# A change to a kernel

A Trainium2 kernel in Tile. Each change is traced through the code before it is run; then its result is given, and at the end why.

## The inputs

From the reference program:

~~~python
D_MODEL = 1024
BATCH = 1
SEQ = 256
DEPTH = 1
SSM_GROUP = 16
SSM_STATE = 64
SSM_WIDTH = D_MODEL // 2
SSM_GROUPS = SSM_WIDTH // SSM_GROUP
HEAD_DIM = 64
N_HEADS = D_MODEL // HEAD_DIM
N_KV = N_HEADS // 4
HPG = N_HEADS // N_KV
ATTN_WIDTH = N_HEADS * HEAD_DIM
KV_WIDTH = N_KV * HEAD_DIM
CMP_BLOCK = 32
CMP_STRIDE = 16
CMP_HIDDEN = 4 * HEAD_DIM
SLC_BLOCK = 64
SLC_TOPK = 16
WINDOW = 512
Q_CHUNK = 64
FORCED_SCORE = 1e4
IN_WIDTH = ATTN_WIDTH + 6 * KV_WIDTH + 3 * N_HEADS + SSM_WIDTH + 2 * D_MODEL
N_GROUPS = 4
EXP_PER_GROUP = 8
N_EXPERTS = N_GROUPS * EXP_PER_GROUP
TOPK_IN_GROUP = 2
D_EXPERT = D_MODEL // 4
MOE_BLOCK = 128
EPS = 1e-6
NEG = -1e30
kernel_name = "hybrid_s5_nsa_hmoe_adaln"
~~~

The reference program's inputs, by name, type and shape:

~~~text
x: float32 [1, 256, 1024]
c: float32 [1, 1024]
ada_w: float32 [1, 1024, 6144]
ada_b: float32 [1, 6144]
norm1_g: float32 [1, 1024]
w_in: float32 [1, 1024, 5168]
ssm_lam_re: float32 [1, 32, 64]
ssm_lam_im: float32 [1, 32, 64]
ssm_log_dt: float32 [1, 32]
ssm_b_re: float32 [1, 32, 64, 16]
ssm_b_im: float32 [1, 32, 64, 16]
ssm_c_re: float32 [1, 32, 16, 64]
ssm_c_im: float32 [1, 32, 16, 64]
ssm_d: float32 [1, 32, 16]
ssm_w_glu: float32 [1, 512, 512]
ssm_w_o: float32 [1, 512, 1024]
nsa_cmp_pos: float32 [1, 2, 32, 64]
nsa_cmp_w1: float32 [1, 2, 2048, 256]
nsa_cmp_w2: float32 [1, 2, 256, 64]
nsa_w_o: float32 [1, 1024, 1024]
w_out: float32 [1, 1024, 1024]
norm2_g: float32 [1, 1024]
moe_w_group: float32 [1, 1024, 4]
moe_b_group: float32 [1, 4]
moe_w_expert: float32 [1, 1024, 32]
moe_b_expert: float32 [1, 32]
moe_w_gate: float32 [1, 32, 1024, 256]
moe_w_up: float32 [1, 32, 1024, 256]
moe_w_down: float32 [1, 32, 256, 1024]
final_g: float32 [1024]
~~~

## The kernel

This version passes the check below. Parts that the changes do not touch are left out, as marked.

~~~python
import math
from contextlib import ExitStack, nullcontext
import concourse.bass as bass
import concourse.tile as tile
from concourse import mybir
from concourse.bass import ds
from concourse._compat import with_exitstack
F32 = mybir.dt.float32
F32R = mybir.dt.float32r
BF16 = mybir.dt.bfloat16
AF = mybir.ActivationFunctionType
ALU = mybir.AluOpType
AX = mybir.AxisListType
PSUM = bass.MemoryType.PSUM
L = 256
D = 1024
EPS = 1e-6
NEG = -1e30
PI = math.pi
MAGIC = 12582912.0
GELU_C = math.sqrt(2.0 / math.pi)
CAP = 64
NE = 32
NW = 4
BLOCKS = [(e, 2, 64) for e in range(0, NW, 2)] + [(e, 4, 32) for e in range(NW, NE, 4)]
NA, NE_, ND, NF, NG = 5, 1, 3, 5, 3
POOL_LO = (("vs", 0), ("vs", 1), ("q1", 0))
_PK = {}
# ... lines 29 to 36 left out
NPK = _n
# ... lines 38 to 40 left out
WIN = ["ks", "kw", "vs", "vw", "q0", "q1", "q2", "q3",
       "ga0", "gs0", "ga1", "gs1", "ga2", "gs2", "ga3", "gs3"]
@with_exitstack
def hybrid(ctx: ExitStack, tc: tile.TileContext, A, out, dbg=None, stop=None):
    nc = tc.nc
    V, S, G, T = nc.vector, nc.scalar, nc.gpsimd, nc.tensor
    if dbg is None:
        def dbg(name, ap):
            return None
    def f32(ap):
        return ap.bitcast(F32)
    cp = ctx.enter_context(tc.tile_pool(name="cp", bufs=1))
    ringA = ctx.enter_context(tc.tile_pool(name="ringA", bufs=NA))
    rings = [ringA]
    turn = [0]
    def set_rings(pools):
        rings[:] = pools
        turn[0] = 0
    def room(name, e, shape, pool=None):
        if pool is None:
            pool = rings[turn[0] % len(rings)]
            turn[0] += 1
        t = pool.tile([128, 2048], F32, name=f"{name}{e}", tag="w")
        n = 1
        for s_ in shape:
            n *= s_
        v = t[:, :n]
        return v.rearrange("p (a b) -> p a b", a=shape[0]) if len(shape) == 2 else v
    class Late:
        def __init__(self, tag_):
            self.tag_ = tag_
        def tile(self, shape, dt, name, tag):
            return proj.tile(shape, dt, name=name, tag=self.tag_)
    def load(src, shape, name, pool=None):
        v = room(name, "", shape, pool)
        nc.sync.dma_start(v, src)
        return v
    prs = ctx.enter_context(ExitStack())
    proj = prs.enter_context(tc.tile_pool(name="proj", bufs=1))
    ssm_stack = ctx.enter_context(ExitStack())
    sp = ssm_stack.enter_context(tc.tile_pool(name="sp", bufs=1, side="right"))
    wps = ctx.enter_context(ExitStack())
    wp = wps.enter_context(tc.tile_pool(name="wp", bufs=1, side="right"))
    prep = ctx.enter_context(ExitStack())
    pp = prep.enter_context(tc.tile_pool(name="pp", bufs=1, side="right"))
    pas, pbs = ctx.enter_context(ExitStack()), ctx.enter_context(ExitStack())
    psa = pas.enter_context(tc.tile_pool(name="psa", bufs=1, space=PSUM, side="right"))
    psb = pbs.enter_context(tc.tile_pool(name="psb", bufs=1, space=PSUM))
    def bank(nm, tag):
        return (psa if tag in ("mm", "o") else psb).tile([128, 512], F32, name=nm, tag=tag, bufs={"mm": 2, "s": 3, "pt": 2, "o": 1}[tag])
    pk = cp.tile([128, NPK1], F32, name="pk")
    x = cp.tile([128, 2, D], F32, name="x")
    for b in range(2):
        nc.sync.dma_start(x[:, b], A["x"][b])
        if b == 0:
            nc.sync.dma_start(pk[:, 0:NPK0], A["pk"][:, 0:NPK0])
    pkb = pp.tile([128, 1024], F32, name="pkb")
    win = {}
    def load_win(nm):
        if nm not in win:
            win[nm] = load(A["win"][WIN.index(nm)], [8, 256], f"win_{nm}")
    ada1, slab = [], []
    for k in range(8):
        ada1.append(load(A["adat"][k], [8, 256], f"ada1_{k}"))
        if k == 1:
            nc.sync.dma_start(pkb, A["pk"][:, NPK1:NPK])
        if k == 6:
            nc.sync.dma_start(pk[:, NPK0:NPK1], A["pk"][:, NPK0:NPK1])
        if k % 2 == 0:
            two = room("slab", k, [2, 1024])
        nc.sync.dma_start(two[:, k % 2], A["w4"][k])
        slab.append(two[:, k % 2])
    rb = cp.tile([1, 36], F32, name="rb")
    nc.sync.dma_start(rb, A["rb"])
    def P(name):
        a, b = _PK[name]
        return pk[:, a:b] if b <= NPK1 else pkb[:, a - NPK1:b - NPK1]
    Vc = sp.tile([128, 16, 2, 160], F32, name="Vc")
    V.memset(Vc, 0.0)
    bw = pp.tile([128, 16, 2, 128], F32, name="bw")
    V.memset(bw, 0.0)
    ident = cp.tile([128, 128], F32, name="ident")
    G.memset(ident, 1.0)
    G.affine_select(out=ident, in_=ident, compare_op=ALU.is_equal, fill=0.0, base=0, pattern=[[-1, 128]], channel_multiplier=1)
    identb = cp.tile([128, 128], BF16, name="identb")
    V.tensor_copy(identb, ident)
    I32 = mybir.dt.int32
    itok = pp.tile([128, 128], I32, name="itok", tag="it")
    G.iota(itok, pattern=[[1, 4], [4, 32]], base=0, channel_multiplier=0)
    tk = pp.tile([128, 128], F32, name="tk")
    V.tensor_copy(tk, itok)
    iq = cp.tile([128, 1], I32, name="iq")
    G.iota(iq, pattern=[[0, 1]], base=0, channel_multiplier=4)
    tq = cp.tile([128, 1], F32, name="tq")
# ... lines 135 to 137 left out
    icmp = cp.tile([128, 16], I32, name="icmp")
    G.iota(icmp, pattern=[[16, 16]], base=31, channel_multiplier=0)
    cend = cp.tile([128, 16], F32, name="cend")
    V.tensor_copy(cend, icmp)
    mask0 = cp.tile([128, 272], BF16, name="mask0")
# ... lines 143 to 146 left out
    maskc1 = cp.tile([128, 16], BF16, name="maskc1")
    V.tensor_scalar(cend, cend, -128.0, None, op0=ALU.add)
    V.tensor_scalar(maskc1, cend, tq, NEG, op0=ALU.is_gt, op1=ALU.mult)
    V.memset(maskc1[:, 15:16], NEG)
    rowv = cp.tile([128, 1], F32, name="rowv")
    V.tensor_scalar(rowv, tq, 31.0, None, op0=ALU.is_ge)
    onesb = cp.tile([128, 128], BF16, name="onesb")
    V.memset(onesb, 1.0)
    ltri = cp.tile([128, 128], BF16, name="ltri")
    G.affine_select(out=ltri, in_=onesb, compare_op=ALU.is_gt, fill=0.0, base=0, pattern=[[1, 128]], channel_multiplier=-1)
    it1 = pp.tile([128, 256], I32, name="it1", tag="it")
    G.iota(it1, pattern=[[1, 256]], base=1, channel_multiplier=0)
    itok1 = cp.tile([128, 256], F32, name="itok1")
    V.tensor_copy(itok1, it1)
    desc = cp.tile([128, 8], F32, name="desc")
    V.tensor_scalar(desc, itok1[:, 0:8], -1.0, 9.0, op0=ALU.mult, op1=ALU.add)
    tok1 = cp.tile([128, 2, 2], F32, name="tok1")
    for b in range(2):
        V.tensor_scalar(tok1[:, b], tq.to_broadcast([128, 2]), 128.0 * b + 1.0, None, op0=ALU.add)
    def rsqrt1(o, last, part, pool, nm):
        v_ = pool.tile([128, 1], F32, name=nm + "v")
        h_ = pool.tile([128, 1], F32, name=nm + "h")
        t_ = pool.tile([128, 1], F32, name=nm + "t")
        V.tensor_scalar(v_, last, part, 1.0 / D, op0=ALU.add, op1=ALU.mult)
        V.tensor_scalar(h_, last, part, -0.5 / D, op0=ALU.add, op1=ALU.mult)
        V.tensor_scalar(o.bitcast(I32), v_.bitcast(I32), -0.5, 1597463007.0, op0=ALU.mult, op1=ALU.add)
        for _ in range(3):
            V.scalar_tensor_tensor(t_, o, h_, o, op0=ALU.mult, op1=ALU.mult)
            V.scalar_tensor_tensor(o, t_, 1.5, o, op0=ALU.add, op1=ALU.mult)
    mp = cp
    csb = mp.tile([128, 8, 32], F32, name="csb")
    ct = mp.tile([128, 8], F32, name="ct")
    S.activation(ct, P("c"), AF.Tanh, scale=0.5)
    V.tensor_scalar(ct, ct, 0.5, 0.5, op0=ALU.mult, op1=ALU.add)
    V.tensor_mul(ct, ct, P("c"))
    V.tensor_copy(csb, ct.unsqueeze(2).to_broadcast([128, 8, 32]))
    scr = sp.tile([128, 4480], F32, name="scr")
    xn = scr[:, 0:2048].rearrange("p (b d) -> p b d", b=2)
    xnT = scr[:, 2048:4096].rearrange("p (k t) -> p k t", k=8)
    ss = mp.tile([128, 2], F32, name="ss")
    rstd = mp.tile([128, 2], F32, name="rstd")
# ... lines 188 to 196 left out
    modT = mp.tile([128, 4, 8], F32, name="modT")
    Gm = mp.tile([128, 2, 8], F32, name="Gm")
    def mod_sum(slot, vec, k, tag):
        pm_k = bank(f"pm{vec}{k}", tag)
        for j in range(2):
            for t in range(4):
                T.matmul(pm_k[32 * t:32 * t + 32, 0:256], lhsT=csb[:, 2 * t + j], rhs=slot[:, 2 * t + j], start=j == 0, stop=j == 1, tile_position=(0, 32 * t))
        ms = (pp if vec == 0 else at).tile([128, 256], F32, name=f"msk{vec}{k}", tag=f"msk{vec}", bufs=2 - vec // 2)
        S.copy(ms, pm_k[:, 0:256])
        return pm_k, ms, vec, k
    def mod_end(pm_k, ms, vec, k):
        for v in range(2):
            T.transpose(pm_k[:, 256 + 128 * v:384 + 128 * v], ms[:, 128 * v:128 * v + 128], ident)
        mr = mp.tile([128, 2], F32, name=f"mr{vec}{k}", tag="mr", bufs=2)
        V.tensor_reduce(mr, pm_k[:, 256:512].rearrange("p (v t r) -> p v t r", v=2, t=4)[:, :, :, 0], axis=AX.X, op=ALU.add)
        V.tensor_add(modT[:, vec:vec + 2, k], mr, P("ada_b").rearrange("p (v k) -> p v k", k=8)[:, vec:vec + 2, k])
        V.scalar_tensor_tensor(Gm[:, vec // 2, k:k + 1], modT[:, vec + 1, k:k + 1], 1.0, P("n1g" if vec == 0 else "n2g")[:, k:k + 1], op0=ALU.add, op1=ALU.mult)
    hTh = proj.tile([128, 8, 256], F32R, name="hTh", tag="hTh")
    hTl = proj.tile([128, 8, 256], F32R, name="hTl", tag="hTl")
    whi = proj.tile([128, 2, 1024], F32R, name="whi", tag="whi")
    wlo = proj.tile([128, 2, 1024], F32R, name="wlo", tag="wlo")
    parts = [0]
    def halves():
        parts[0] += 1
        return whi[:, parts[0] % 2], wlo[:, parts[0] % 2]
    def flat(a_):
        return a_.rearrange("p m t -> p (m t)")
    def split(src, nm, npart=2):
# ... lines 225 to 237 left out
    def mm3(o, ah, al, bh, bl, start, stop):
        T.matmul(o, lhsT=ah, rhs=bh, start=start, stop=False)
        T.matmul(o, lhsT=ah, rhs=bl, start=False, stop=False)
        pe_last[0] = T.matmul(o, lhsT=al, rhs=bh, start=False, stop=stop)
    ADA = {"vc": 8, "ks": 9, "kw": 10, "vs": 11, "vw": 12, "ng": 13, "gs1": 14, "gs3": 15,
           "q0": 16, "gs0": 17, "q1": 18, "ga0": 19, "q2": 20, "ga1": 21, "q3": 22, "ga2": 23}
    SUM = {"ga0": 16, "q2": 17, "ga1": 18, "gs2": 19, "ga2": 20, "ga3": 21, "nwo1": 22, "nwo3": 23}
    def tick(nm):
        while mod_due:
            with tc.issue_after(pe_last[0].ins):
                mod_end(*mod_due.pop(0))
        if nm in ADA:
            with tc.issue_after((pool_last if ADA[nm] > 15 else pe_last)[0].ins):
                ada_next(ADA[nm])
        if nm in SUM:
            ada_sum(SUM[nm])
    def mmtile(nm):
        return psa.tile([128, 512], F32, name=nm, tag="mm", bufs=2)
    def proj_T(nm):
        load_win(nm)
        w = split(win[nm], nm)
        o = mmtile(f"pj_{nm}").rearrange("p (m t) -> p m t", m=2)
        for k in range(8):
            for m in range(2):
                c = slice(128 * m, 128 * m + 128)
                mm3(o[:, m], w[k][0][:, c], w[k][1][:, c], hTh[:, k], hTl[:, k], k + m == 0, k + m == 8)
        tick(nm if nm != "q0" else "")
        return o
    def proj_N(nm):
        load_win(nm)
        w = split(win[nm], nm)
        o = mmtile(f"pj_{nm}").rearrange("p (m t) -> p m t", m=2)
        for k in range(8):
            for b in range(2):
                sl = slice(128 * b, 128 * b + 128)
                h_, l_ = hTh[:, k, sl], hTl[:, k, sl]
                mm3(o[:, b], h_, l_, w[k][0], w[k][1], k + b == 0, k + b == 8)
        tick(nm)
        return o
    onesc = cp.tile([128, 128], F32, name="onesc")
    V.memset(onesc, 1.0)
    agr = {}
    def ada_next(sl):
# ... lines 281 to 287 left out
        a_ = agr[sl] = late.tile([128, 256], F32, name=f"agr{sl}", tag="agr", bufs=2)
# ... lines 289 to 299 left out
    def ada_sum(sl):
        with tc.issue_after(pe_last[0].ins):
            g = sl - 16
            pr_ = bank(f"prs{g}", "s")
            g_ = gb[g // 4][:, 256 * (g % 4):256 * (g % 4) + 256]
            T.matmul(pr_[:, 0:256], lhsT=onesc, rhs=agr[sl], start=True, stop=True)
            V.tensor_add(g_, g_, pr_[:, 0:256])
    U = scr[:, 3456:4480].rearrange("p (b g c) -> p b g c", b=2, g=16)
    o4 = [mmtile(f"pj_u{i}").rearrange("p (b n) -> p b n", b=2) for i in range(2)]
    o4 += [bank(f"pj_{nm}", tag).rearrange("p (m t) -> p m t", m=2) for nm, tag in (("kc", "o"), ("vc", "s"))]
    for k in range(8):
        mod_end(*mod_sum(ada1[k], 0, k, "s"))
        hf = pp.tile([128, 256], F32, name=f"hf{k}", tag="hf", bufs=2)
# ... lines 313 to 333 left out
    Wt = wp.tile([128, 16, 2, 128], F32, name="Wt")
    Tt = sp.tile([128, 16, 128], F32, name="Tt")
    Vt = Vc[:, :, :, 32:160]
    pows = sp.tile([128, 5, 2, 16], F32, name="pows")
    pwA = sp.tile([128, 8, 2, 16], F32, name="pwA")
    pwB = sp.tile([128, 8, 2, 16], F32, name="pwB")
    aS = sp.tile([128, 3, 2, 2, 16], F32, name="aS")
    def tiny(name):
        return pp.tile([128, 16], F32, name=name)
    dt_ = tiny("dt_")
    lrdt, mag, th, n_, r_, q_, sn, sh_, cs_ = (tiny(n) for n in ("lrdt", "mag", "th", "n_", "r_", "q_", "sn", "sh_", "cs_"))
    ebits = pp.tile([128, 16], mybir.dt.int32, name="ebits")
    def exp_(o, a_):
        V.tensor_scalar(r_, a_, -88.2, 88.2, op0=ALU.max, op1=ALU.min)
        V.tensor_scalar(n_, r_, 1.0 / math.log(2.0), MAGIC, op0=ALU.mult, op1=ALU.add)
        V.tensor_scalar(n_, n_, -MAGIC, None, op0=ALU.add)
        V.scalar_tensor_tensor(r_, n_, -0.693359375, r_, op0=ALU.mult, op1=ALU.add)
        V.scalar_tensor_tensor(r_, n_, 2.12194440e-4, r_, op0=ALU.mult, op1=ALU.add)
        S.activation(q_, r_, AF.Tanh, scale=0.5)
        V.tensor_scalar(ebits, n_, 127.0, 8388608.0, op0=ALU.add, op1=ALU.mult)
        V.tensor_scalar(r_, q_, -1.0, 1.0, op0=ALU.mult, op1=ALU.add)
        V.reciprocal(r_, r_)
        V.scalar_tensor_tensor(r_, q_, 1.0, r_, op0=ALU.add, op1=ALU.mult)
        V.tensor_mul(o, r_, ebits.bitcast(F32))
# ... lines 358 to 368 left out
    V.tensor_scalar(q_, r_, 0.25, None, op0=ALU.mult)
# ... lines 370 to 375 left out
        V.scalar_tensor_tensor(sn, sn, a_, sh_, op0=ALU.add, op1=ALU.mult)
        V.scalar_tensor_tensor(cs_, cs_, b_, sh_, op0=ALU.add, op1=ALU.mult)
    V.scalar_tensor_tensor(sn, sn, 1.0, q_, op0=ALU.add, op1=ALU.mult)
    V.scalar_tensor_tensor(cs_, cs_, -0.5, sh_, op0=ALU.add, op1=ALU.mult)
    V.tensor_scalar(cs_, cs_, 1.0, None, op0=ALU.add)
    for _ in range(2):
        V.tensor_mul(q_, sn, sn)
        V.scalar_tensor_tensor(sn, sn, 2.0, cs_, op0=ALU.mult, op1=ALU.mult)
# ... lines 384 to 388 left out
    def cmul2(ore, oim, ar, ai, br, bi, t1, t2, t3, t4):
        for e, o_, p_, q_, a_, b_ in ((G, ore, br, bi, t1, t2), (V, oim, bi, br, t3, t4)):
            e.tensor_mul(a_, ar, p_)
            e.tensor_mul(b_, ai, q_)
            (e.tensor_sub if e is G else e.tensor_add)(o_, a_, b_)
    def cmul(eng, ore, oim, ar, ai, br, bi, t1, t2):
        eng.tensor_mul(t1, ar, br)
        eng.tensor_mul(t2, ai, bi)
        eng.tensor_sub(ore, t1, t2)
        eng.tensor_mul(t1, ar, bi)
        eng.tensor_mul(t2, ai, br)
        eng.tensor_add(oim, t1, t2)
# ... lines 401 to 417 left out
    def bc(a):
        return a.unsqueeze(2).to_broadcast([128, 16, 16])
    def h3(a):
        return a.rearrange("p (g h) -> p g h", g=16)
    B0 = pp.tile([128, 16, 2, 32], F32, name="B0")
    G.memset(B0, 0.0)
    bcur = [[pp.tile([128, 16, 16], F32, name=f"b{r}{i}") for r in range(2)] for i in range(2)]
    gw = pp.tile([128, 2, 16, 16], F32, name="gw")
# ... lines 426 to 450 left out
    pk4 = pp.tile([128, 9, 2, 16], F32, name="pk4")
# ... lines 452 to 461 left out
    for i_ in range(3):
        if i_:
            sq, sq_ = pp.tile([128, 2, 16], F32, name=f"sq{i_}"), sq
# ... lines 465 to 469 left out
    sct = sp.tile([128, 2, 16, 8], F32, name="sct")
    sct2 = sp.tile([128, 2, 16, 8], F32, name="sct2")
    R = sp.tile([128, 3, 16, 9], F32, name="R")
# ... lines 473 to 495 left out
    skip = pp.tile([32, 16, 32], F32, name="skip")
# ... lines 497 to 509 left out
    adar = ctx.enter_context(tc.tile_pool(name="adar", bufs=1))
    adt = adar.tile([128, 2048], F32, name="adt", tag="w").rearrange("p (h t n) -> p h t n", h=2, t=4)
    ringE = ctx.enter_context(tc.tile_pool(name="ringE", bufs=NE_))
# ... lines 513 to 521 left out
    def sc8(a):
        return a.unsqueeze(3).to_broadcast([128, 2, 16, 8])
    sctv = [sp.tile([128, 2, 16, 8], F32, name=f"sctv{i}") for i in range(2)]
# ... lines 525 to 557 left out
    at = ap_.enter_context(tc.tile_pool(name="at", bufs=1))
    cmps = ctx.enter_context(ExitStack())
    cz = cmps.enter_context(tc.tile_pool(name="cz", bufs=1, side="right"))
    KV2 = cz.tile([128, 2, 4, 128], F32, name="KV2")
    for i, nm in enumerate(("kc", "vc")):
# ... lines 563 to 576 left out
    with tc.issue_after(kv_last.ins):
        for q in range(4):
            for jp in range(4):
                S.copy(Tt4[32 * jp:32 * jp + 32, q, :, 32 * jp:128], pst[32 * q:32 * q + 32, :, 0:128 - 32 * jp])
    def gelu2(o, ps_, tmp, tmp2, scale=None):
        S.activation(tmp, ps_, AF.Square)
        V.tensor_scalar(tmp, tmp, 0.044715, 1.0, op0=ALU.mult, op1=ALU.add)
        V.tensor_mul(tmp, tmp, ps_)
        S.activation(tmp2, tmp, AF.Tanh, scale=GELU_C)
        V.scalar_tensor_tensor(o, tmp2, 1.0, ps_, op0=ALU.add, op1=ALU.mult)
    KS = at.tile([128, 4, 528], F32R, name="KS")
    KL = at.tile([128, 4, 528], F32R, name="KL")
    for gp in range(2):
        G.memset(f32(KL[64 - 64 * gp:128 - 64 * gp].rearrange("p (m two) t -> p m two t", two=2)[:, :, gp]), 0.0)
    def keys(nm, offs):
        o = proj_T(nm)
        for gp in range(2):
            own = slice(64 * gp, 64 * gp + 64)
            for b in range(2):
                src = o[own, :, 128 * b:128 * b + 128]
                for hv in range(2):
                    hs = slice(64 * hv, 64 * hv + 64)
                    dst = KS[hs].rearrange("p (m two) t -> p m two t", two=2)[:, :, gp, offs[b]:offs[b] + 128]
                    (S.copy if hv == gp else V.tensor_copy)(dst, src)
                V.tensor_sub(KL[own].rearrange("p (m two) t -> p m two t", two=2)[:, :, gp, offs[b]:offs[b] + 128], src,
                             f32(KS[own].rearrange("p (m two) t -> p m two t", two=2)[:, :, gp, offs[b]:offs[b] + 128]))
    keys("ks", (128, 0))
    pc = psb.tile([128, 512], F32, name="pc", tag="pt", bufs=2)
    for n in range(4):
# ... lines 606 to 609 left out
        blk = cz.tile([128, 2, 4, 4, 16], F32, name=f"blk{n}", tag="blk", bufs=2)
# ... lines 611 to 619 left out
    ch = cz.tile([128, 256], F32, name="ch")
    ca = cz.tile([128, 256], F32, name="ca")
    cb = cz.tile([128, 256], F32, name="cb")
    gelu2(ch, pc[:, 0:256], ca, cb)
    pch = psb.tile([128, 512], F32, name="pch", tag="pt", bufs=2)
    for m in range(2):
        T.transpose(pch[:, 128 * m:128 * m + 128], ch[:, 128 * m:128 * m + 128], ident)
    hid = cz.tile([128, 2, 128], F32, name="hid")
    S.activation(hid, pch[:, 0:256], AF.Copy, scale=0.5)
    pkc = psb.tile([128, 512], F32, name="pkc", tag="pt", bufs=2)
# ... lines 630 to 639 left out
    vcn = at.tile([64, 64], F32, name="vcn")
    S.copy(vcn, pkc[0:64, 64:128])
    vcz = at.tile([64, 2, 4, 64], F32, name="vcz")
    bm = at.tile([64, 4], F32, name="bm")
    V.tensor_reduce(bm, ident[0:64, 0:64].rearrange("p (h n) -> p h n", n=16), axis=AX.X, op=ALU.add)
    rep = at.tile([64, 2, 2, 2, 16], F32, name="rep")
# ... lines 646 to 648 left out
    pvr = psb.tile([128, 512], F32, name="pvr", tag="pt", bufs=2)
# ... lines 650 to 658 left out
    vv = at.tile([128, 2, 2, 256], F32, name="vv")
    for i, nm in enumerate(("vs", "vw")):
# ... lines 661 to 668 left out
    ogs = at.tile([48, 256], F32, name="ogs")
# ... lines 670 to 672 left out
    gt = at.tile([128, 2, 48], F32, name="gt")
    V.tensor_copy(gt, og[:, 256:384].rearrange("p (b c) -> p b c", b=2)[:, :, 0:48])
    V.tensor_scalar(gt, gt, 0.5, 0.5, op0=ALU.mult, op1=ALU.add)
    dbg("gt", gt)
    dbg("KS", f32(KS))
    stp = ap_.enter_context(tc.tile_pool(name="stp", bufs=1))
    sys_ = ctx.enter_context(ExitStack())
    sy = sys_.enter_context(tc.tile_pool(name="sy", bufs=1, side="right"))
    yTh = stp.tile([128, 4, 256], F32R, name="yTh")
    yTl = stp.tile([128, 4, 256], F32R, name="yTl")
    y_last = [None]
    def outputs(o, hb, tl):
        for jj in range(4):
            for m in range(3):
                for q in range(4):
                    gp = 8 * hb + 4 * tl + q
                    dst = o[32 * q:32 * q + 32, tl].rearrange("p (b j c) -> p j b c", b=2, j=4)[:, jj]
                    if m == 0:
                        lw, rw = Tt[:, gp, 32 * jj:32 * jj + 32], U[:, :, gp]
                    else:
                        lw, rw = Vt[:, gp, m - 1, 32 * jj:32 * jj + 32], Ls[:, 0:8, m - 1, gp].rearrange("p k s -> p s k")
                    y_last[0] = T.matmul(dst, lhsT=lw, rhs=rw, start=m == 0, stop=m == 2, tile_position=(0, 32 * q))
    for hb in range(2):
# ... lines 696 to 698 left out
        of = o.rearrange("p m t -> p (m t)")
        ya = sy.tile([128, 512], F32, name=f"ya{hb}", tag="ya")
        yb = sy.tile([128, 512], F32, name=f"yb{hb}", tag="yb")
# ... lines 702 to 709 left out
    gbp = ctx.enter_context(tc.tile_pool(name="gbp", bufs=1, side="right"))
    gb = [gbp.tile([128, 1024], F32, name=f"gb{i}") for i in range(2)]
# ... lines 712 to 714 left out
    late = lats.enter_context(tc.tile_pool(name="late", bufs=1, side="right"))
    oTh = late.tile([128, 8, 256], F32R, name="oTh")
    oTl = late.tile([128, 8, 256], F32R, name="oTl")
    ats = ctx.enter_context(ExitStack())
    aw = ats.enter_context(tc.tile_pool(name="aw", bufs=1, side="right"))
    def glu():
# ... lines 721 to 729 left out
        for mh in range(2):
            h_, l_ = flat(yTh[:, 2 * mh:2 * mh + 2]), flat(yTl[:, 2 * mh:2 * mh + 2])
            za = aw.tile([128, 768], F32, name=f"za{mh}", tag="pr", bufs=2)[:, 0:512]
            zb = aw.tile([128, 768], F32, name=f"zb{mh}", tag="pr", bufs=2)[:, 0:512]
# ... lines 734 to 739 left out
    def gate(nm):
        o = proj_T(nm)
        tg[nm] = late.tile([128, 512], F32, name=f"t_{nm}")
        S.activation(tg[nm], flat(o), AF.Tanh, scale=0.5)
    def ssm_out(n):
        gate(f"gs{n}")
        t = tg[f"gs{n}"]
        w = split(load(A["wso"][n], [4, 256], f"wso{n}"), f"wso{n}", 1)
        o = mmtile(f"p2_{n}").rearrange("p (m t) -> p m t", m=2)
        for k in range(4):
            for m in range(2):
                c = slice(128 * m, 128 * m + 128)
                mm3(o[:, m], w[k][0][:, c], w[k][1][:, c], yTh[:, k], yTl[:, k], k + m == 0, k + m == 4)
        V.scalar_tensor_tensor(t, t, 1.0, flat(o), op0=ALU.add, op1=ALU.mult)
    FILL = ((lambda: ssm_out(0),), (lambda: gate("ga0"), lambda: ssm_out(1)), (lambda: gate("ga1"), lambda: ssm_out(2)),
            (lambda: gate("ga2"), lambda: gate("ga3"), lambda: ssm_out(3)))
    for qc in range(4):
        G2_, ip = qc // 2, qc % 2
        o = proj_T(f"q{qc}") if qc else q0
        QS = aw.tile([128, 2, 2, 256], F32R, name=f"QS{qc}", tag="QS", bufs=2)
# ... lines 760 to 766 left out
        SC = aw.tile([128, 2, 4, 16], F32, name=f"SC{qc}", tag="SC", bufs=2)
        po = psa.tile([128, 2, 256], F32, name=f"po{qc}", tag="o", bufs=1)
        pTs = [None, None]
        for ii in range(2):
            for gp in range(2):
# ... lines 772 to 775 left out
                s0 = psb.tile([128, 512], F32, name=f"s0{nm}", tag="s", bufs=3)
                s1 = psb.tile([128, 512], F32, name=f"s1{nm}", tag="s", bufs=3)
                s2 = psb.tile([128, 512], F32, name=f"s2{nm}", tag="s", bufs=3)
                def score(s_, t0, c0, n, masks):
                    T.matmul(s_[:, 0:n], lhsT=QS[:, ii, gp, t0:t0 + 128], rhs=KS[:, g, c0:c0 + n], start=True, stop=False)
                    T.matmul(s_[:, 0:n], lhsT=QS[:, ii, gp, t0:t0 + 128], rhs=KL[:, g, c0:c0 + n], start=False, stop=False)
                    for z, (a_, b_, m_) in enumerate(masks):
                        T.matmul(s_[:, a_:b_], lhsT=identb, rhs=m_, start=False, stop=z == len(masks) - 1)
# ... lines 784 to 786 left out
                st = aw.tile([128, 4, 4], F32, name=f"st{nm}", tag="st", bufs=4)
# ... lines 788 to 793 left out
                pr = aw.tile([128, 768], F32, name=f"pr{nm}", tag="pr", bufs=2)
# ... lines 795 to 802 left out
                pta = psb.tile([128, 512], F32, name=f"pta{nm}", tag="pt", bufs=2)
                ptb = psb.tile([128, 512], F32, name=f"ptb{nm}", tag="pt", bufs=2)
# ... lines 805 to 808 left out
                pT = aw.tile([128, 768], F32, name=f"pT{nm}", tag="pT", bufs=2)
# ... lines 810 to 818 left out
        cst = aw.tile([128, 2, 4], F32, name=f"cst{qc}", tag="cst", bufs=2)
        cst2 = aw.tile([128, 2, 4], F32, name=f"cst2{qc}", tag="cst2", bufs=2)
        V.tensor_reduce(cst, SC, axis=AX.X, op=ALU.max)
        V.tensor_tensor(SC, SC, cst.unsqueeze(3).to_broadcast([128, 2, 4, 16]), op=ALU.subtract)
        S.activation(SC, SC, AF.Exp, scale=0.125)
        V.tensor_reduce(cst, SC, axis=AX.X, op=ALU.add)
# ... lines 825 to 829 left out
        V.tensor_tensor(SC, SC, cst2.unsqueeze(3).to_broadcast([128, 2, 4, 16]), op=ALU.mult)
        ptc = psb.tile([128, 512], F32, name=f"ptc{qc}", tag="pt", bufs=2)
        for b in range(2):
            T.transpose(ptc[0:64, 128 * b:128 * b + 128], SC[:, b].rearrange("p h n -> p (h n)"), ident)
        pTc = aw.tile([64, 256], F32, name=f"pTc{qc}", tag="pTc", bufs=2)
# ... lines 835 to 849 left out
    ringD = ctx.enter_context(tc.tile_pool(name="ringD", bufs=ND))
# ... lines 851 to 853 left out
    mg = mgs.enter_context(tc.tile_pool(name="mg", bufs=1))
    perm = mg.tile([128, 128], F32, name="perm")
    V.tensor_scalar(perm, itok1[:, 0:128], tq, 1.0, op0=ALU.subtract, op1=ALU.is_equal)
    G2, sh2 = Gm[:, 1], modT[:, 2]
    g1b, g2b = gb
    wr = P("wr").rearrange("p (k e) -> p k e", k=8)
    wrs = mp.tile([128, 8, 36], F32, name="wrs")
    V.tensor_tensor(wrs, wr, G2.unsqueeze(2).to_broadcast([128, 8, 36]), op=ALU.mult)
    mgh = mg.tile([128, 8, 256], F32R, name="mgh")
    mgl = mg.tile([128, 8, 256], F32R, name="mgl")
    for m4 in range(4):
        ta, ts_ = tg[f"ga{m4}"], tg[f"gs{m4}"]
        w1s = split(nwo[m4], f"nwo{m4}")
        o1 = psb.tile([128, 2, 256], F32, name=f"p1_{m4}", tag="s", bufs=3)
# ... lines 868 to 872 left out
        V.scalar_tensor_tensor(ta, ta, 1.0, flat(o1), op0=ALU.add, op1=ALU.mult)
        V.tensor_add(ta, ta, ts_)
        S.activation(flat(mgh[:, 2 * m4:2 * m4 + 2]), ta, AF.Copy, scale=0.5)
        V.scalar_tensor_tensor(flat(mgl[:, 2 * m4:2 * m4 + 2]), ta, 0.5, flat(f32(mgh[:, 2 * m4:2 * m4 + 2])), op0=ALU.mult, op1=ALU.subtract)
    dbg("mgh", f32(mgh))
    prb = psa.tile([128, 512], F32, name="prb", tag="mm", bufs=2)
    for k in range(8):
        T.matmul(prb[0:1, 0:36], lhsT=sh2[:, k:k + 1], rhs=wr[:, k], start=k == 0, stop=k == 7)
    V.tensor_add(rb, rb, prb[0:1, 0:36])
    T.matmul(prb[:, 0:36], lhsT=onesc[0:1], rhs=rb, start=True, stop=True)
    rbias = mp.tile([128, 36], F32, name="rbias")
    S.copy(rbias, prb[:, 0:36])
    lats.close()
    ringF = ctx.enter_context(tc.tile_pool(name="ringF", bufs=NF, side="right"))
    pbs.close()
    pm_ = ctx.enter_context(tc.tile_pool(name="pm_", bufs=1, space=PSUM))
    ss2 = mp.tile([128, 2, 4], F32, name="ss2")
    plg = psa.tile([128, 2, 36], F32, name="plg", tag="o", bufs=1)
    px_due, pl_due = [], []
    def x2_T(n, b, xT):
        px = pm_.tile([128, 2, 128], F32, name=f"px{n}{b}", tag=f"acc{n % 2}{b}")
        for m in range(2):
            T.transpose(px[:, m], x[:, b, 256 * n + 128 * m:256 * n + 128 * m + 128], ident)
        S.copy(xT[:, :, 128 * b:128 * b + 128], px)
        pl_due.append((n, b, xT))
    def x2_logits(n, b, xT):
        for m in range(2):
            pe_last[0] = T.matmul(plg[:, b], lhsT=xT[:, m, 128 * b:128 * b + 128], rhs=wrs[:, 2 * n + m], start=n + m + b == 0, stop=n + m + b == 5)
    for n in range(4):
        wo = split(wout[n], f"wout{n}")
        cs = slice(256 * n, 256 * n + 256)
        tmp = mg.tile([128, 2, 256], F32, name=f"x2t{n}", tag="x2t", bufs=1)
        xT = mg.tile([128, 2, 256], F32, name=f"xT{n}", tag="xT", bufs=2)
        for b in range(2):
            sl = slice(128 * b, 128 * b + 128)
            o = mmtile(f"x2_{n}{b}")[:, 0:256]
            for k in range(8):
                mm3(o, mgh[:, k, sl], mgl[:, k, sl], wo[k][0], wo[k][1], k == 0, k == 7)
            with tc.issue_after(pe_last[0].ins):
                if pl_due:
                    x2_logits(*pl_due.pop(0))
                if px_due:
                    x2_T(*px_due.pop(0))
            V.tensor_tensor(tmp[:, b], o, g1b[:, cs], op=ALU.mult)
            V.tensor_add(x[:, b, cs], x[:, b, cs], tmp[:, b])
            S.activation(tmp[:, b], x[:, b, cs], AF.Square, accum_out=ss2[:, b, n:n + 1])
            px_due.append((n, b, xT))
    x2_T(*px_due.pop(0))
    while pl_due:
        x2_logits(*pl_due.pop(0))
    acc = [[pm_.tile([128, 512], F32, name=f"acc{b}{h}", tag=f"acc{b}{h}") for h in range(2)] for b in range(2)]
    with tc.issue_after(pe_last[0].ins):
        for h in range(2):
            for b in range(2):
# ... lines 927 to 931 left out
    rp = rq.enter_context(tc.tile_pool(name="rp", bufs=1, side="right"))
    mo = cp
    low8 = wr.rearrange("p k e -> p (k e)")[:, 0:64].rearrange("p (i j) -> p i j", i=8)
    V.tensor_tensor(low8, desc.unsqueeze(1).to_broadcast([128, 8, 8]), desc.unsqueeze(2).to_broadcast([128, 8, 8]), op=ALU.is_gt)
    rstd2 = rp.tile([128, 2], F32, name="rstd2")
    part = rp.tile([128, 2], F32, name="part")
# ... lines 938 to 941 left out
    lg = rp.tile([128, 2, 36], F32, name="lg")
# ... lines 943 to 945 left out
    pmr = ctx.enter_context(tc.tile_pool(name="pmr", bufs=1, space=PSUM, side="right"))
    for h in range(2):
        for b in range(2):
            f_ = slice(512 * h, 512 * h + 512)
            S.activation(x[:, b, f_], x[:, b, f_], AF.Copy, scale=rstd2[:, b:b + 1])
    def rt_(name, shape):
        return rp.tile([128, 2] + shape, F32, name=name)
    def bc3(a_, n):
        return a_.unsqueeze(2).to_broadcast([128, 2, n])
    def rank(vals, n, nm):
        cmp_ = csb.rearrange("p a b -> p (a b)")[:, 0:4 * n * n].rearrange("p (b i z j) -> p b i z j", b=2, i=n, z=2)
        r_ = rt_("rank" + nm, [n])
        one, oth = vals.unsqueeze(3).to_broadcast([128, 2, n, n]), vals.unsqueeze(2).to_broadcast([128, 2, n, n])
        V.tensor_tensor(cmp_[:, :, :, 1], one, oth, op=ALU.is_equal)
        V.tensor_tensor(cmp_[:, :, :, 0], one, oth, op=ALU.is_lt)
        V.tensor_tensor(cmp_[:, :, :, 1], cmp_[:, :, :, 1], low8[:, 0:n, 0:n].unsqueeze(1).to_broadcast([128, 2, n, n]), op=ALU.mult)
        V.tensor_reduce(r_, cmp_.rearrange("p b i z j -> p b i (z j)"), axis=AX.X, op=ALU.add)
        return r_
    gl = lg[:, :, 0:4]
    grank, goh, em, el = rank(gl, 4, "g"), rt_("goh", [4]), rt_("em", [4, 8]), rt_("el", [8])
    V.tensor_scalar(goh, grank, 0.5, None, op0=ALU.is_lt)
    gob = goh.unsqueeze(3).to_broadcast([128, 2, 4, 8])
    V.tensor_tensor(em, lg[:, :, 4:36].rearrange("p b (g e) -> p b g e", g=4), gob, op=ALU.mult)
    V.tensor_reduce(el, em.rearrange("p b g e -> p b e g"), axis=AX.X, op=ALU.add)
    erank, sel, msel = rank(el, 8, "e"), rt_("sel", [8]), rt_("msel", [32])
    V.tensor_scalar(sel, erank, 1.5, None, op0=ALU.is_lt)
    rw = mo.tile([128, 2, 2, 32], F32, name="rw")
    rk1, wsel = rw[:, 0], rw[:, 1]
    mselb = rp.tile([128, 2, 32], BF16, name="mselb")
    for m_ in (mselb, msel):
        V.tensor_tensor(m_.rearrange("p b (g e) -> p b g e", g=4), sel.unsqueeze(2).to_broadcast([128, 2, 4, 8]), gob, op=ALU.mult)
    prk = pmr.tile([128, 512], F32, name="prk", tag="dn1")[:, 0:96].rearrange("p (a e) -> p a e", a=3)
    T.matmul(prk[:, 0], lhsT=ltri, rhs=mselb[:, 0], start=True, stop=False)
# ... lines 979 to 981 left out
    T.matmul(prk[:, 2], lhsT=onesb, rhs=mselb[:, 1], start=False, stop=True)
    V.scalar_tensor_tensor(rk1[:, :, 0:NW], prk[:, 0:2, 0:NW], 1.0, msel[:, :, 0:NW], op0=ALU.add, op1=ALU.mult)
    V.scalar_tensor_tensor(rk1[:, :, NW:NE], prk[:, 0:2, NW:NE], CAP - 31.0, msel[:, :, NW:NE], op0=ALU.add, op1=ALU.mult)
    room_ = proj.tile([128, 2048], F32, name="room_", tag="wlo")
    xe = room_[:, 0:1024].rearrange("p (k s) -> p k s", k=8)
    O2 = room_[:, 1024:1536].rearrange("p (h b s) -> p h b s", h=2, b=2)
    OT2 = room_[:, 1536:2048].rearrange("p (h d) -> p h d", h=2)
    ty2 = g1b.rearrange("p (h d) -> p h d", h=2)
    count, due, dve_last, dve_half, act_last = [0], [], [None], [None], [None]
    def masks(i):
        e0, n, s_ = BLOCKS[i]
        O4 = O2[:, i % 2].rearrange("p b (e s) -> p b e s", e=n)
        for b in range(2):
            V.tensor_tensor(O4[:, b], rk1[:, b, e0:e0 + n].unsqueeze(2).to_broadcast([128, n, s_]), itok1[:, CAP - s_:CAP].unsqueeze(1).to_broadcast([128, n, s_]), op=ALU.is_equal)
        return O2[:, i % 2]
    own = mo.tile([128, 3, 4], F32, name="own")
# ... lines 998 to 1001 left out
    O_ = masks(0)
    mgs.close()
    mx = ctx.enter_context(ExitStack())
    mw = mx.enter_context(tc.tile_pool(name="mw", bufs=2))
    t2 = pk[:, 0:512].rearrange("p (h d) -> p h d", h=2)
    ringG = mx.enter_context(tc.tile_pool(name="ringG", bufs=NG))
    rest = rings[turn[0] % 6:] + rings[:turn[0] % 6]
    set_rings([adar, Late("hTh"), Late("hTl")] + rest[:4] + [ringD] + [ringF] * NF + [ringD] * 2 + rest[4:] + [Late("whi")] + [ringG] * NG)
    def gather(O, S_, nm):
        pg = pmr.tile([128, 4, 128], F32, name=f"pg{nm}", tag="pg")
        for k in range(8):
            for b in range(2):
                T.matmul(pg[:, k % 4, 0:S_], lhsT=x[:, b, 128 * k:128 * k + 128], rhs=O[:, b, 0:S_], start=b == 0, stop=b == 1)
            if k % 2:
                S.activation(xe[:, k, 0:S_], pg[:, k % 4, 0:S_], AF.Identity, bias=sh2[:, k:k + 1], scale=G2[:, k:k + 1])
            else:
                dve_last[0] = V.tensor_scalar(xe[:, k, 0:S_], pg[:, k % 4, 0:S_], G2[:, k:k + 1], sh2[:, k:k + 1], op0=ALU.mult, op1=ALU.add)
            if k == 3:
                dve_half[0] = dve_last[0]
    def slots(M, O, mt, mine, nm):
        pm = pmr.tile([128, 512], F32, name=f"pmeta{nm}", tag="pg")[0:M, 0:5]
        for b in range(2):
            T.matmul(pm, lhsT=O[:, b, 0:M], rhs=mt[:, b], start=b == 0, stop=b == 1)
        ws = mw.tile([128, 2], F32, name=f"ws{nm}", tag="ws", bufs=4)
        wt = mw.tile([128, 4], F32, name=f"wt{nm}", tag="wt")
        V.tensor_mul(wt[0:M], pm[:, 0:4], mine[0:M])
        V.tensor_reduce(ws[0:M, 0:1], wt[0:M], axis=AX.X, op=ALU.add)
        V.tensor_copy(ws[0:M, 1:2], pm[:, 4:5])
        return ws
    def ffn_block(n_e, s_, ws, wgu, wdn, nm, last, then=None):
        M = s_ * n_e
        gu = pmr.tile([128, 512], F32, name=f"gu{nm}", tag="gu")
        for k in range(8):
            for e in range(n_e):
                r = slice(s_ * e, s_ * e + s_)
                gl_ = T.matmul(gu[r], lhsT=xe[:, k, r], rhs=wgu(e, k), start=k == 0, stop=k == 7, tile_position=(0, s_ * e))
        if due:
            with tc.issue_after(gl_.ins):
                due.pop()()
        OT = OT2[:, count[0] % 2]
        V.tensor_scalar(OT[0:M], itok1[0:M], ws[0:M, 1:2], None, op0=ALU.is_equal)
        t = t2[:, count[0] % 2]
        count[0] += 1
        S.activation(t[0:M], gu[0:M, 0:256], AF.Tanh, scale=0.5)
        V.scalar_tensor_tensor(t[0:M], t[0:M], 1.0, gu[0:M, 0:256], op0=ALU.add, op1=ALU.mult)
        V.tensor_tensor(t[0:M], t[0:M], gu[0:M, 256:512], op=ALU.mult)
        if then:
            then()
        pa_ = pmr.tile([128, 512], F32, name=f"pa{nm}", tag="dn1")[:, 0:256].rearrange("p (c t) -> p c t", c=2)
        for c in range(2):
            T.transpose(pa_[:, c, 0:M], t[0:M, 128 * c:128 * c + 128], ident[0:M, 0:M])
        ac = mw.tile([128, 2, 128], F32, name=f"ac{nm}", tag="ac")
        S.activation(ac[:, :, 0:M], pa_[:, :, 0:M], AF.Copy, scale=0.5)
        for h in range(2):
            dn = (pmr if h else pm_).tile([128, 512], F32, name=f"dn{nm}{h}", tag=f"dn{h}")
            for c in range(2):
                for e in range(n_e):
                    r = slice(s_ * e, s_ * e + s_)
                    T.matmul(dn[r], lhsT=ac[:, c, r], rhs=wdn(e, c)[:, 512 * h:512 * h + 512], start=c == 0, stop=c == 1, tile_position=(0, s_ * e))
            ty = ty2[:, h]
            for c in (slice(0, 512),):
                act_last[0] = V.scalar_tensor_tensor(ty[0:M, c], dn[0:M, c], ws[0:M, 0:1], g2b[0:M, 512 * h + c.start:512 * h + c.stop], op0=ALU.mult, op1=ALU.mult)
        def sums():
            for h in range(2):
                for b in range(2):
                    sl = slice(128 * b, 128 * b + 128)
                    T.matmul(acc[b][h], lhsT=OT[0:M, sl], rhs=ty2[0:M, h], start=False, stop=last)
        if last:
            sums()
        else:
            due.append(sums)
    def weights():
        gm, gtmp, gsum, m1, m2 = rt_("gm", []), rt_("gtmp", [4]), rt_("gsum", []), rt_("m1", []), rt_("m2", [])
        o1, o2, etmp = rt_("o1", [8]), rt_("o2", [8]), rt_("etmp", [8])
        V.tensor_reduce(gm, gl, axis=AX.X, op=ALU.max)
        V.tensor_tensor(gtmp, gl, bc3(gm, 4), op=ALU.subtract)
        S.activation(gtmp, gtmp, AF.Exp)
        V.tensor_scalar(o1, erank, 0.5, None, op0=ALU.is_lt)
        V.tensor_sub(o2, sel, o1)
        V.tensor_reduce(m1, el, axis=AX.X, op=ALU.max)
        V.tensor_tensor(etmp, o2, el, op=ALU.mult)
        V.tensor_reduce(m2, etmp, axis=AX.X, op=ALU.add)
        V.tensor_sub(m2, m2, m1)
        S.activation(m2, m2, AF.Exp)
        V.tensor_reduce(gsum, gtmp, axis=AX.X, op=ALU.add)
        V.reciprocal(gsum, gsum)
        V.tensor_scalar(m1, m2, 1.0, None, op0=ALU.add)
# ... lines 1089 to 1091 left out
        V.tensor_tensor(o1, o1, bc3(m1, 8), op=ALU.mult)
        V.tensor_tensor(o2, o2, bc3(m2, 8), op=ALU.mult)
        V.tensor_add(o1, o1, o2)
        V.tensor_tensor(wsel.rearrange("p b (g e) -> p b g e", g=4), o1.unsqueeze(2).to_broadcast([128, 2, 4, 8]), gob, op=ALU.mult)
        meta = mo.tile([128, 2, 8, 5], F32, name="meta")
        V.tensor_copy(meta[:, :, :, 0:4], wsel.rearrange("p b (q e) -> p b q e", e=4))
        V.tensor_copy(meta[:, :, :, 4], tok1[:, :, 0:1].to_broadcast([128, 2, 8]))
        dbg("rk1", rk1)
        dbg("wsel", wsel)
        cnt = mo.tile([128, 32], I32, name="cnt")
        last_ = rp.tile([128, 32], F32, name="last_")
        V.tensor_copy(last_[:, 0:NW], prk[:, 2, 0:NW])
        V.tensor_scalar(last_[:, NW:NE], prk[:, 2, NW:NE], CAP - 32.0, None, op0=ALU.add)
        V.tensor_copy(cnt, last_)
        cmx = mo.tile([128, 1], I32, name="cmx")
        V.tensor_reduce(cmx, last_, axis=AX.X, op=ALU.max)
        return meta, cnt, cmx
    def prepared(i):
        e0, n_e, _ = BLOCKS[i]
        gather(O_, 128, f"q{i}")
        if i == 0:
            with tc.issue_after(dve_half[0].ins):
                rest_.append(weights())
            rq.close()
        return slots(128, O_, rest_[0][0][:, :, e0 // 4], own[:, 2 if n_e == 4 else e0 % 4 // 2], f"q{i}")
    rest_, wss = [], []
    for i, (e0, n_e, s_) in enumerate(BLOCKS):
        last = e0 + n_e == NE
        egu = [[None, None] for _ in range(n_e)]
        order_ = [(e, h) for e in range(n_e) for h in range(2)] if n_e == 2 else [(e, h) for h in range(2) for e in range(n_e)]
        for e, h in order_:
            egu[e][h] = load(A["egu"][e0 + e][:, 4 * h:4 * h + 4], [4, 512], f"gu{e0 + e}{h}")
        if not last:
            edn = [load(A["edn"][e0 + e], [2, 1024], f"ed{e0 + e}") for e in range(n_e)]
        else:
            edn = [room("edl", e, [2, 1024]) for e in range(n_e)]
            for h in range(2):
                for e in range(n_e):
                    last_ld = nc.sync.dma_start(edn[e][:, :, 512 * h:512 * h + 512], A["edn"][e0 + e][:, :, 512 * h:512 * h + 512])
        if i == 0:
            wss.append(prepared(0))
        if not last:
            with tc.issue_after(dve_last[0].ins):
                O_ = masks(i + 1)
        ffn_block(n_e, s_, wss[i], lambda e, k: egu[e][k // 4][:, k % 4], lambda e, c: edn[e][:, c], f"q{e0}", last,
                  None if last else lambda: wss.append(prepared(i + 1)))
    _, cnt, cmx = rest_[0]
    with tc.issue_after(last_ld.ins):
        fg = load(A["fg"].to_broadcast([128, 1024]), [1024], "fg")
    ss3 = mo.tile([128, 2, 2], F32, name="ss3")
    rstd3 = mo.tile([128, 2], F32, name="rstd3")
    part3 = mo.tile([128, 2], F32, name="part3")
    def squares():
        for h in range(2):
            for b in range(2):
                S.activation(room_[:, 512 * b:512 * b + 512], acc[b][h], AF.Square, accum_out=ss3[:, b, h:h + 1])
            if h == 0:
                V.tensor_scalar(part3, ss3[:, :, 0], D * EPS, None, op0=ALU.add)
    with tc.issue_after(act_last[0].ins):
        squares()
    cmax = nc.values_load(cmx[0:1, 0:1], min_val=0, max_val=256 + CAP - 32)
    with tc.If(cmax > CAP):
        with tc.For_i(0, NE) as e:
            ce = nc.values_load(cnt[0:1, ds(e, 1)], min_val=0, max_val=256 + CAP - 32)
            for blk_ in range(1, 256 // CAP + 1):
                with tc.If(ce > CAP * blk_):
                    nm = f"g{blk_}"
                    gu_ = [load(A["egu"][ds(e, 1), :, 4 * h:4 * h + 4].rearrange("o p k n -> p (o k) n"), [4, 512], f"gu{nm}{h}") for h in range(2)]
                    dn_ = load(A["edn"][ds(e, 1)].rearrange("o p k n -> p (o k) n"), [2, 1024], f"ed{nm}")
                    rc = mw.tile([128, 2, 2, 1], F32, name=f"rc{nm}", tag="rc")
                    V.tensor_copy(rc, rw[:, :, :, ds(e, 1)])
                    V.tensor_scalar(rc[:, 0], rc[:, 0], -float(CAP * blk_), None, op0=ALU.add)
                    gm_ = mw.tile([128, 2, 5], F32, name=f"gm{nm}", tag="gm")
# ... lines 1165 to 1167 left out
                    O = O2[:, 0]
                    V.tensor_tensor(O[:, :, 0:64], rc[:, 0].to_broadcast([128, 2, 64]), itok1[:, 0:64].unsqueeze(1).to_broadcast([128, 2, 64]), op=ALU.is_equal)
                    gather(O, 64, nm)
                    for b in range(2):
# ... lines 1172 to 1179 left out
    for b, c0, n in ((0, 0, 512), (0, 512, 512), (1, 0, 512), (1, 512, 512)):
        c, a_ = slice(c0, c0 + n), acc[b][c0 // 512][:, c0 % 512:c0 % 512 + n]
        if (b, c0) == (1, 0):
            S.activation(x[:, b, c], a_, AF.Copy, scale=rstd3[:, b:b + 1])
            G.tensor_mul(x[:, b, c], x[:, b, c], fg[:, c])
        else:
            V.scalar_tensor_tensor(x[:, b, c], a_, rstd3[:, b:b + 1], fg[:, c], op0=ALU.mult, op1=ALU.mult)
        nc.sync.dma_start(ov[b][:, c], x[:, b, c])
    return
def _lay(i):
    import numpy as np
    def kp(a):
        return a.reshape(-1, 128).T
# ... lines 1193 to 1203 left out
    pk["dskip"] = np.tile(i["ssm_d"][0].reshape(16, 32).T, (4, 1))
# ... lines 1205 to 1214 left out
    for n, nm in enumerate(("kc", "vc", "ks", "vs", "kw", "vw")):
# ... lines 1216 to 1228 left out
    o["wout"] = i["w_out"][0].reshape(8, 128, 4, 256).transpose(2, 1, 0, 3)
    gu = np.concatenate([i["moe_w_gate"][0].reshape(32, 8, 128, 256), i["moe_w_up"][0].reshape(32, 8, 128, 256)], axis=-1)
    o["egu"] = gu.transpose(0, 2, 1, 3)
    o["edn"] = i["moe_w_down"][0].reshape(32, 2, 128, 1024).transpose(0, 2, 1, 3)
    o["rb"] = np.concatenate([i["moe_b_group"][0], i["moe_b_expert"][0]])[None]
    aw = i["ada_w"][0].reshape(8, 128, 6, 8, 128)
# ... lines 1235 to 1238 left out
    o["ada_b"] = i["ada_b"]
    o["fg"] = i["final_g"][None]
    return {n: np.ascontiguousarray(a) for n, a in o.items()}
def kernel(**inputs):
# ... lines 1243 to 1248 left out
    arrays, A = {}, {}
    for name, a in _lay({n: _np.asarray(v) for n, v in inputs.items()}).items():
        arrays[f"in_{name}_dram"] = a
        A[name] = nc.dram_tensor(f"in_{name}_dram", a.shape, _mybir.dt.from_np(a.dtype), kind="ExternalInput").ap()
    out = nc.dram_tensor("out_0_dram", (1, L, D), F32, kind="ExternalOutput").ap()
    with _tile.TileContext(nc, schedule_with_timeline_sim=True) as tc:
        hybrid(tc, A, out)
    r = _run(nc, [arrays], core_ids=[0])
    return r.results[0]["out_0_dram"]
~~~

## The check

Each version is built for the chip and then run in the instruction-level simulator with its race detector on. The run must end, and the outputs must be finite and agree with the reference within bounds. A version can fail by a data race, a semaphore race, a deadlock, NaN or inf, wrong values, a read of memory that it has not written, or a refusal by the build. The simulator fills memory that was never written with NaN and refuses most reads of bytes that still belong to an earlier tile. Tile gives a tile its slot at its first write; tiles of one tag take their slots in the order in which the code first writes them, while other ready work may be reordered; a deadlock over slots is found when the kernel is built.

## Change 1, to the kernel above

~~~diff
--- before.py
+++ after.py
@@ -22,7 +22,8 @@
 CAP = 64
 NE = 32
 NW = 4
-BLOCKS = [(e, 2, 64) for e in range(0, NW, 2)] + [(e, 4, 32) for e in range(NW, NE, 4)]
+QUADS = [(e, 4, 32) for e in range(NW, NE, 4)]
+BLOCKS = QUADS[:2] + [(0, 2, 64)] + QUADS[2:3] + [(2, 2, 64)] + QUADS[3:]
 NA, NE_, ND, NF, NG = 5, 1, 3, 5, 3
 POOL_LO = (("vs", 0), ("vs", 1), ("q1", 0))
 _PK = {}
@@ -1008,14 +1009,15 @@
     rest = rings[turn[0] % 6:] + rings[:turn[0] % 6]
     set_rings([adar, Late("hTh"), Late("hTl")] + rest[:4] + [ringD] + [ringF] * NF + [ringD] * 2 + rest[4:] + [Late("whi")] + [ringG] * NG)
     def gather(O, S_, nm):
-        pg = pmr.tile([128, 4, 128], F32, name=f"pg{nm}", tag="pg")
         for k in range(8):
+            if k % 2 == 0:
+                pg = pmr.tile([128, 512], F32, name=f"pg{nm}{k}", tag=("pg", "gu")[k // 2 % 2])[:, 0:256].rearrange("p (k s) -> p k s", k=2)
             for b in range(2):
-                T.matmul(pg[:, k % 4, 0:S_], lhsT=x[:, b, 128 * k:128 * k + 128], rhs=O[:, b, 0:S_], start=b == 0, stop=b == 1)
+                T.matmul(pg[:, k % 2, 0:S_], lhsT=x[:, b, 128 * k:128 * k + 128], rhs=O[:, b, 0:S_], start=b == 0, stop=b == 1)
             if k % 2:
-                S.activation(xe[:, k, 0:S_], pg[:, k % 4, 0:S_], AF.Identity, bias=sh2[:, k:k + 1], scale=G2[:, k:k + 1])
+                S.activation(xe[:, k, 0:S_], pg[:, k % 2, 0:S_], AF.Identity, bias=sh2[:, k:k + 1], scale=G2[:, k:k + 1])
             else:
-                dve_last[0] = V.tensor_scalar(xe[:, k, 0:S_], pg[:, k % 4, 0:S_], G2[:, k:k + 1], sh2[:, k:k + 1], op0=ALU.mult, op1=ALU.add)
+                dve_last[0] = V.tensor_scalar(xe[:, k, 0:S_], pg[:, k % 2, 0:S_], G2[:, k:k + 1], sh2[:, k:k + 1], op0=ALU.mult, op1=ALU.add)
             if k == 3:
                 dve_half[0] = dve_last[0]
     def slots(M, O, mt, mine, nm):
@@ -1032,6 +1034,8 @@
         M = s_ * n_e
         gu = pmr.tile([128, 512], F32, name=f"gu{nm}", tag="gu")
         for k in range(8):
+            if last and due and k == 4:
+                due.pop()()
             for e in range(n_e):
                 r = slice(s_ * e, s_ * e + s_)
                 gl_ = T.matmul(gu[r], lhsT=xe[:, k, r], rhs=wgu(e, k), start=k == 0, stop=k == 7, tile_position=(0, s_ * e))
@@ -1116,18 +1120,26 @@
         return slots(128, O_, rest_[0][0][:, :, e0 // 4], own[:, 2 if n_e == 4 else e0 % 4 // 2], f"q{i}")
     rest_, wss = [], []
     for i, (e0, n_e, s_) in enumerate(BLOCKS):
-        last = e0 + n_e == NE
+        last = i == len(BLOCKS) - 1
+        if last:
+            fg = load(A["fg"].to_broadcast([128, 1024]), [1024], "fg")
         egu = [[None, None] for _ in range(n_e)]
         order_ = [(e, h) for e in range(n_e) for h in range(2)] if n_e == 2 else [(e, h) for h in range(2) for e in range(n_e)]
-        for e, h in order_:
+        for e, h in order_[:n_e] if last else order_:
             egu[e][h] = load(A["egu"][e0 + e][:, 4 * h:4 * h + 4], [4, 512], f"gu{e0 + e}{h}")
+        if last:
+            for e in range(n_e):
+                egu[e][1] = room("gul", e, [4, 512])
+            for q in range(0, 4, 2):
+                for e in range(n_e):
+                    nc.sync.dma_start(egu[e][1][:, q:q + 2], A["egu"][e0 + e][:, 4 + q:6 + q])
         if not last:
             edn = [load(A["edn"][e0 + e], [2, 1024], f"ed{e0 + e}") for e in range(n_e)]
         else:
             edn = [room("edl", e, [2, 1024]) for e in range(n_e)]
             for h in range(2):
                 for e in range(n_e):
-                    last_ld = nc.sync.dma_start(edn[e][:, :, 512 * h:512 * h + 512], A["edn"][e0 + e][:, :, 512 * h:512 * h + 512])
+                    nc.sync.dma_start(edn[e][:, :, 512 * h:512 * h + 512], A["edn"][e0 + e][:, :, 512 * h:512 * h + 512])
         if i == 0:
             wss.append(prepared(0))
         if not last:
@@ -1136,8 +1148,7 @@
         ffn_block(n_e, s_, wss[i], lambda e, k: egu[e][k // 4][:, k % 4], lambda e, c: edn[e][:, c], f"q{e0}", last,
                   None if last else lambda: wss.append(prepared(i + 1)))
     _, cnt, cmx = rest_[0]
-    with tc.issue_after(last_ld.ins):
-        fg = load(A["fg"].to_broadcast([128, 1024]), [1024], "fg")
+    set_rings([ringF])
     ss3 = mo.tile([128, 2, 2], F32, name="ss3")
     rstd3 = mo.tile([128, 2], F32, name="rstd3")
     part3 = mo.tile([128, 2], F32, name="part3")
~~~

### Trace

**Step 1. The diff in order.**
- Hunk 1: `BLOCKS` becomes e0 = 4, 8 (quads), 0 (pair), 12 (quad), 2 (pair), 16, 20, 24, 28 (quads). It touches mask columns, `own`, `meta`, ring turns and names.
- Hunk 2: `gather` replaces one `pg` tile with four tiles, tags pg, gu, pg, gu, each with a view of 2 × 128.
- Hunk 3: in `ffn_block`, the last block runs the pending `sums` at k == 4, inside the `gu` accumulation.
- Hunk 4: `last` goes by position. `fg` is loaded before the last block, `egu[e][1]` becomes a room filled by two DMAs, and `last_ld` goes.
- Hunk 5: the `issue_after(last_ld.ins)` goes and `set_rings([ringF])` comes in.

**Step 2. Does the new order cover the experts once?** `QUADS` is 4, 8, 12, 16, 20, 24, 28. `QUADS[:2]`, `QUADS[2:3]` and `QUADS[3:]` are 4, 8 / 12 / the rest, and the pairs are 0 and 2. That is 28 + 4 = 32 experts in 9 blocks. The last is e0 = 28, so `i == len(BLOCKS) - 1` picks the block the old test picked. The old test would still have picked it.

**Step 3. Indices per block.** i = 0: e0 = 4, n = 4, s = 32. `masks(0)` compares `rk1[:, b, 4:8]` with `itok1[:, 32:64]`, values 33..64. `rk1[:, :, NW:NE]` carries `CAP - 31.0` = 33 added, so position 0 gives 33. `own[:, 2]` and `meta[:, :, 1]` are used. i = 2: e0 = 0, s = 64, values 1..64 against `prk + 1`, `own[:, 0]`, meta 0. i = 4: e0 = 2, `own[:, 2 % 4 // 2]` = 1, meta 0. All are tied to e0 and n_e, not to i. The fill of `own` is left out, but it stands before `O_ = masks(0)` and the same three indices were used before. `O2[:, i % 2]` still alternates.

**Step 4. The PSUM tiles of `gather`.** Each tile is [128, 512] fp32, 2 KiB, one bank; the view takes 256 columns. k = 0, 1 write columns 0 and 1 of tag pg; k = 2, 3 tag gu; k = 4, 5 pg; k = 6, 7 gu. `k % 2` agrees in matmul and readers. Does `start=b == 0` harm a neighbour? The Trainium skill's PSUM page says the flag clears bits of the whole bank and not data; k = 0 has run both b before k = 1 starts, so no open sum loses its bits. `pmr` still has tags pg, gu, dn1: no bank is added.

**Step 5. Is a live `gu` overwritten?** In `ffn_block` the block's `gu` is read by the Tanh and by two V instructions, the last being `V.tensor_tensor(t[0:M], t[0:M], gu[0:M, 256:512]...)`. Only then comes `if then: then()`, which calls `gather`. Nothing after `then()` reads `gu`. So the k = 2 tile takes the slot after those reads. The next block's `gu` follows the k = 6, 7 reads, which produce the `xe` it needs anyway.

**Step 6. Can the slots form a cycle?** First writes on tag pg: k0, k4, `pmeta`, next k0. On gu: gather k2, gather k6, ffn `gu`. Gather k4 needs the xe evacuations of k0, k1; these need `xe` free, that is the current block's gate/up matmuls done, which precede in code. `pmeta` needs k4, k5 evacuated. For i = 0 `weights()` sits behind `dve_half[0]`, the V evacuation at k = 2 (assigned when k == 3). It reads `prk` (dn1) and waits on no later gather. `slots` reads its `meta` afterwards. Each wait points backwards in code.

**Step 7. `sums` in the middle of `gu`.** i = 8: k = 0..3 run for four experts, then `due.pop()()` runs block 7's closure with its own M = 128, OT = `OT2[:, 1]`, and `last` = False. It writes the `acc` banks with start False, while `gu` is another bank. The bits of `gu` are untouched and k = 4 accumulates on. `ty2` was written by block 7's V instructions, which depend on `dn` only. Does a later writer of `ty2` get in first? The last block's `ty` comes after its `dn`, later in code than this read. After the pop `if due:` is false, and the last block's own `sums()` runs with stop true. The queue holds exactly one entry, since each block pops before it appends.

**Step 8. Ring turns.** The list has 3 + 4 + 1 + 5 + 2 + 2 + 1 + 3 = 21 entries, one per slot. Blocks take 12, 12, 6, 12, 6, 12, 12, 12: 84 before the last. `fg` is turn 84, 84 % 21 = 0, `adar`. The last block takes 85..96, indices 1..12: h = 0 halves at 1..4, `gul` at 5..8, `edl` at 9..12. The tile before `fg` in `adar` is turn 63, in the block covering 60..71, already consumed. Block 1 takes turns 12..23; 21..23 wait for block 0's first three tiles, freed by its gate/up matmuls. No cycle.

**Step 9. The last weights.** `order_` for n_e = 4 is h = 0 for four experts first, so `order_[:n_e]` loads precisely these. The conditional covers the whole iterable. q = 0 fills rows 0:2 from 4:6, q = 2 fills 2:4 from 6:8. All 2048 columns are written before `wgu` reads k = 4..7. The two DMAs write disjoint bytes and each reader's dependency covers its bytes.

**Step 10. `fg` across the overflow path.** `fg` must live until the final multiplies. With 21 rings, the overflow's 12 loads would start at turn 97 = index 13 and reach index 3, passing index 0, which is `adar` with one slot: that would demand the slot of `fg`. `set_rings([ringF])` closes this: those loads take the five ringF slots only, whose tiles (`gul3`, `edl0..3`) end with the last block. Twelve tiles over five slots, three per `If`: blk 2 takes slots 3, 4, 0, blk 1's use being finished in code. ringF stays open to the end. The overflow's ffn call is left out; `due` is empty when it begins.

**Step 11. The removed order.** `issue_after(last_ld.ins)` only placed a DMA in a queue; the readers of `fg` wait on their data dependency. No printed line still names `last_ld`. New tile names (`pgq00`, `gul0`) do not clash with `guq4` or `gu280`.

**Step 12. Values.** Expert contributions enter `acc` in another order, an fp32 rounding change only. Initialisation of `acc` precedes all blocks.

**Step 13. Weighing.** No fault was met. The riskiest new access is the `fg` slot against the overflow loads, closed by `set_rings([ringF])`; second is `gather` using the gu bank, closed by `then()` standing after the last read of `gu`. The remaining doubt lies in slot handling under the conditional loop and in lines left out. The forecast is that the version passes.

Verdict before the run: it passes the check (chance of passing: 88 in 100).

### Result

The version passed the check. It also gave the right result on a Trainium2 chip.

## Why change 1 passed

A near version deadlocked:

~~~text
DeadlockException: Deadlock detected!
Tile edg3_5900 (needed by I-5690, BassTileConditionalBlock from kernel.py::1163) is waiting for a slot of tag 'w' of pool 'adar' (bufs=1); all of that tag's slots are held by fg_5564.
If the tiles on a line above must be live at the same time, raise bufs= for their tag or give some of them another tag.
  line 1264, in kernel: with _tile.TileContext(nc, schedule_with_timeline_sim=True) as tc:
~~~

From that version to this one:

~~~diff
--- before.py
+++ after.py
@@ -1149,4 +1149,5 @@
                   None if last else lambda: wss.append(prepared(i + 1)))
     _, cnt, cmx = rest_[0]
+    set_rings([ringF])
     ss3 = mo.tile([128, 2, 2], F32, name="ss3")
     rstd3 = mo.tile([128, 2], F32, name="rstd3")
~~~

The riskiest place is the slot of `fg`. It is now loaded before the last block and stays live until the closing multiplies.

The ring list has 21 entries. The eight earlier blocks use 6 × 12 + 2 × 6 = 84 turns, so `fg` takes index 0, `adar`, which has one slot. The last block uses turns 85 to 96. Without `set_rings([ringF])` the overflow loads start at index 13: `blk_` 1 takes 13 to 15, `blk_` 2 takes 16 to 18, and `blk_` 3 takes 19, 20 and 0. The third of these is its `edn` load, exactly the `edg3` that the message finds waiting for tag 'w' of pool 'adar' behind `fg_5564`. `fg` is read only after the conditional, so the slot can never be freed.

`set_rings([ringF])` sends all twelve overflow loads to five slots whose last tiles, `gul3` and `edl0` to `edl3`, end with the last block.

The old kernel was protected by its order: `fg` came after all 96 block loads, at index 12, and the twelve overflow loads (13 to 20, 0 to 3) never returned to it. The rule of first-write slots comes from the check's description; the message confirms the case.

The trace in hindsight. Step 10 decided it and named the very slot that the near version's message names. Step 7 is false in "which depend on `dn` only": the `ty` instructions also read `ws[0:M, 0:1]` and `g2b`; the conclusion stands. Its "each block pops before it appends" also fails for block 0, where `due` is empty; at most one entry is still queued. The 21 entries of step 8 rest on six rings, inferred from `turn[0] % 6`, since the line that sets them is left out; the message naming `adar` agrees. Steps 3 and 10 could not check the fill of `own` and the overflow's ffn call, both left out, and said so. The pass settles the doubt about building the conditional loop; the chip run gave the right result.

To carry over. When a long-lived tile's load is moved within a rotating list of pools, compute its index and then walk the later loads, those in conditional blocks included, to see whether any comes back to its slot before its last read.
